# A change to a kernel

A Trainium2 kernel in raw Bass. Each change is traced through the code before it is run; then its result is given, and at the end why.

## The inputs

From the reference program:

~~~python
D_MODEL = 1024
BATCH = 1
SEQ = 256
DEPTH = 2
N_MIXERS = 4
EPS = 1e-6
Q_BLOCK = 128
CHUNK = 128
MLA_HEADS = 8
MLA_NOPE = 128
MLA_ROPE = 64
MLA_V = 128
MLA_Q_LORA = 384
MLA_KV_LORA = 256
ROPE_THETA = 10000.0
DIFF_HEADS = 8
DIFF_HD = D_MODEL // (2 * DIFF_HEADS)
MLSTM_HEADS = 8
MLSTM_QK = D_MODEL // 2 // MLSTM_HEADS
MLSTM_V = D_MODEL // MLSTM_HEADS
RET_HEADS = D_MODEL // 256
RET_QK = 256
RET_V = 2 * D_MODEL // RET_HEADS
FFN_HIDDEN = 2816
CONV_W = 3
DEPTH_2 = 1
HEAD_DIM = 64
MOBA_HEADS = 8
MOBA_BLOCK = 256
MOBA_TOPK = 3
DSA_HEADS = 8
DSA_MAX_TOPK = 256
IDX_HEADS = 8
IDX_DIM = 64
N_GROUPS = 4
EXPERTS_PER_GROUP = 8
N_EXPERTS = N_GROUPS * EXPERTS_PER_GROUP
EXPERT_TOPK = 2
EXPERT_FF = 512
DISPATCH_BLOCK = 256
Q_CHUNK = 128
RMS_EPS = 1e-6
NEG = -1e30
MOBA_WIDTH = MOBA_HEADS * HEAD_DIM
DSA_WIDTH = DSA_HEADS * HEAD_DIM
IDX_SCALE = (IDX_HEADS * IDX_DIM) ** -0.5
IN_COLS = sum(IN_SIZES)
SPLIT_POINTS = tuple(int(v) for v in np.cumsum(IN_SIZES)[:-1])
def setup_inputs(seed=0):
    out = dict(first_inputs(seed))
    for name, value in second_inputs(seed + 1).items():
        if name != "x":
            out[name + "_2"] = value
    return out
def setup_inputs(seed=0):
    import zlib
    import numpy as np
    out = dict(_drawn_inputs(seed))
    spreads = {}
    factors = {'ffn_conv_b': 3.262,
     'diff_subln_g': 3.859,
     'g_mix_2': 4.96,
     'g_ffn_2': 4.033,
     'b_group_2': 8.0,
     'b_expert_2': 8.0,
     'g_final_2': 2.836}
    for name, (base, spread) in spreads.items():
        noise = np.random.default_rng([zlib.crc32(name.encode()), seed]).standard_normal(out[name].shape)
        drawn = base * np.exp(spread * noise) if base else spread * noise
        out[name] = __import__('jax').numpy.asarray(drawn.astype(out[name].dtype))
    for name, factor in factors.items():
        out[name] = (out[name] * factor).astype(out[name].dtype)
    return out
~~~

## The kernel

This version passes the check below. Parts that the changes do not touch are left out, as marked.

~~~python
from contextlib import ExitStack
import numpy as np
import concourse.bass as bass
from concourse import mybir
F32 = mybir.dt.float32
F32R = mybir.dt.float32r
I32 = mybir.dt.int32
ALU = mybir.AluOpType
ACT = mybir.ActivationFunctionType
AX = mybir.AxisListType.X
P = 128
S = 256
NT = S // P
D = 1024
KT = D // P
EPS = 1e-6
NEG = -1e30
QL, KVL = 384, 256
MH, MN, MR = 8, 128, 64
# ... lines 20 to 22 left out
HD_SCALE = float(HD) ** -0.5
F = 2816
FT = F // P
# ... lines 26 to 41 left out
C_ID, C_TRI, C_ONE, C_IOTA = 0, 128, 256, 384
# ... lines 43 to 65 left out
STAGES = {"mla_att": (MH, 1), "diff_att": (DH, 2), "hyb_att": (8, 2)}
QKV = ["q0", "k0", "q1", "k1", "q2", "v0", "k2", "v1", "q3", "v2", "k3", "v3"]
GATES = {1: [0, 1], 2: [2], 3: [3], 4: [4], 5: [5], 6: [6], 7: [7]}
def plan():
    G, A, BANK, TURN = {}, {}, [], []
# ... lines 71 to 78 left out
    def groups(name, n, banks=None):
        G[name] = len(BANK)
        for x in range(n):
            one(banks and banks[x])
# ... lines 83 to 95 left out
        steps, two = STAGES[name]
# ... lines 97 to 122 left out
            groups("par", 3, [4, 5, 6])
        elif s == 6:
            groups("mla_o", 4, [4, 5, 6, 7])
# ... lines 126 to 128 left out
    groups("x2", 4, [0, 1, 2, 3])
    groups("diff_q", 5, [4, 5, 6, 7, 2])
    def diff_beside(s):
        if s in (6, 8, 10):
            groups(f"diff_t{s // 2 - 3}", 1, [2])
        if s in (0, 4):
            groups(f"diff_v{s // 4}", 2, [4, 5])
        elif s in (1, 3, 5):
            groups(f"diff_q{s}", 1, [6])
        elif s == 7:
# ... lines 139 to 145 stand in the diff
    groups("caus", 1, [3])
    def hyb_beside(s):
        if s == 0:
            groups("vb", 2, [2, 4])
# ... lines 150 to 168 left out
def build(nc, A, cst, out):
    G, A_, BANK, TURNS, W = plan()
    ctx = ExitStack()
    with ctx:
        def sb(name, shape, dt=F32):
            return ctx.enter_context(nc.sbuf_tensor(name, shape, dt))
        def sem(name):
            return ctx.enter_context(nc.semaphore(name))
        bank = [ctx.enter_context(nc.psum_tensor(f"bank{b}", [P, 512], F32)) for b in range(8)]
        with nc.sbuf_tensor("raw", [P, RING, PIECE], F32) as raw, \
                nc.sbuf_tensor("parts", [P, PARTS, 2, PIECE], F32R) as both:
            high, low = both[:, :, 0, :], both[:, :, 1, :]
        ring = sb("ring", [P, 3 * RING, HALF])
        cs = sb("cs", [P, C_END])
        prow = sb("prow", [P, 5, P])
# ... lines 184 to 189 stand in the diff
        h = sb("h", [P, NT, D])
        xn = sb("xn", [P, NT, D])
        with nc.sbuf_tensor("xh", [P, KT, S], F32R) as xh, nc.sbuf_tensor("xl", [P, KT, S], F32R) as xl:
            pass
        xspare = sb("xspare", [P, 2 * HALF])
        hh, hl = sb("hh", [P, 4, S], F32R), sb("hl", [P, 4, S], F32R)
        st = sb("st", [P, 64])
# ... lines 197 to 199 left out
        def view(at, n):
            return room[:, at:at + n]
# ... lines 202 to 217 left out
        def duo(x, j, t, k0=0, n=S):
            i = (2 * x + j) % 6
            at = S * t + k0
# ... lines 221 to 223 left out
        cq, ckv = (xh[:, 0:3], xl[:, 0:3]), (xh[:, 3:5], xl[:, 3:5])
        qaT, kaT = r3(view(0, 1024), b=S), r3(view(1024, 1024), b=S)
        qbT, kbT = r3(view(2048, 1024), b=S), r3(view(3072, 1024), b=S)
# ... lines 227 to 232 stand in the diff
        diag = r3(view(7168, NT * P), b=P)
        scale_row = lamp[:, :, :].rearrange("p a b -> p (a b)")
# ... lines 235 to 257 left out
        bank_full = [sem(f"bank_full{b}") for b in range(8)]
        bank_moved = [sem(f"bank_moved{b}") for b in range(8)]
        arrived, second_half = [sem(f"arrived{c}") for c in range(SLOTS)], [sem(f"second_half{x}") for x in range(3)]
        slots_used = sem("slots_used")
        piece_here = [sem(f"piece_here{b}") for b in range(RING)]
        high_ready, low_ready, pieces_used = sem("high_ready"), sem("low_ready"), sem("pieces_used")
        x_high = sem("x_high")
        gpre_here, gpost_here = sem("gpre_here"), sem("gpost_here")
        s_const, s_tables, s_rows, s_x, s_gains, s_mla = (
            sem(n) for n in ("s_const", "s_tables", "s_rows", "s_x", "s_gains", "s_mla"))
# ... lines 268 to 274 stand in the diff
        pair_squares, logged = sem("pair_squares"), sem("logged")
        o_ready, scored, diag_ready = sem("o_ready"), sem("scored"), sem("diag_ready")
        rectified, gate_scaled = sem("rectified"), sem("gate_scaled")
        lam_dots, lam_exps = sem("lam_dots"), sem("lam_exps")
        up_full, centre, conv_done = sem("up_full"), sem("centre"), sem("conv_done")
        conv_step, g_squared, g_inner, tanhed, g_half, hid_high, hid_ready = (
            sem(n) for n in ("conv_step", "g_squared", "g_inner", "tanhed", "g_half", "hid_high", "hid_ready"))
        params_set, ffn_full = sem("params_set"), sem("ffn_full")
        rows_scaled, row_scale, maxima, logits_exp, mask_ready, flag_ready = (
            sem(n) for n in ("rows_scaled", "row_scale", "maxima", "logits_exp", "mask_ready", "flag_ready"))
        sel_ready, xg_full, xg_ready, h1_full, h3_full, silu_ready, hidden_ready = (
            sem(n) for n in ("sel_ready", "xg_full", "xg_ready", "h1_full", "h3_full", "silu_ready", "hidden_ready"))
        hidT_full, hidT_ready, selT_full, selT_ready, y_full, y_high, y_low, pos_step, moe_full = (
            sem(n) for n in ("hidT_full", "hidT_ready", "selT_full", "selT_ready", "y_full", "y_high", "y_low",
                             "pos_step", "moe_full"))
# ... lines 290 to 295 stand in the diff
            eng.wait_ge(bank_moved[BANK[g]], TURNS[g] + 1)
        tail = [(W["end"] - RING + x) % RING for x in range(RING)]
# ... lines 298 to 312 left out
        ident = cs[:, C_ID:C_ID + P]
# ... lines 314 to 323 left out
        HALVES = [(t, q) for q in range(2) for t in range(NT)]
        block = ctx.enter_context(nc.Block())
        @block.sync
        def _(sp):
            def load(p, moves, turn=0):
                if p >= RING:
                    sp.wait_ge(low_ready, p - RING + 1 + TURN * turn)
                for dst, src in moves:
                    sp.dma_start(dst, src).then_inc(piece_here[p % RING], 16)
# ... lines 333 to 339 left out
                    p += 1
            def rows_on(dst, src):
# ... lines 342 to 348 stand in the diff
                    sp.wait_ge(h_ready, 2 * n)
                for g in range(G["mla_down"], G["mla_down"] + 4) if n == 0 else ():
                    moved(sp, g)
                sp.dma_start(gpost[:, :], src.partition_broadcast(P)).then_inc(gpost_here, 16)
            for t in range(NT):
                sp.dma_start(h[:, t, :], A["x"][0, t * P:t * P + P, :]).then_inc(s_x, 16)
            sp.dma_start(cs[:, C_ID:C_ID + P], cst[:, C_ID:C_ID + P]).then_inc(s_const, 16)
# ... lines 356 to 359 left out
            sp.dma_start(cs[:, P:], cst[:, P:]).then_inc(s_tables, 16)
            sp.dma_start(gpost[:, 0:QL], A["mla_q_norm_g"][0].partition_broadcast(P)).then_inc(s_mla, 16)
            sp.dma_start(gpost[:, QL:QL + KVL], A["mla_kv_norm_g"][0].partition_broadcast(P)).then_inc(s_mla, 16)
# ... lines 363 to 365 left out
            for l in range(2):
                for w in range(2):
                    rows_on(prow[44 * w:44 * w + 44, 2 * l, :], A["ffn_conv_w"][l, w])
# ... lines 369 to 375 stand in the diff
            sp.dma_start(br[:, 0:NG], A["b_group_2"][0].partition_broadcast(P)).then_inc(s_gains, 16)
            sp.dma_start(br[:, NG:], A["b_expert_2"][0].partition_broadcast(P)).then_inc(s_gains, 16)
            sp.dma_start(wr[:, :, 0:NG], A["w_group_2"][0].rearrange("(p k) n -> p k n", p=P)).then_inc(s_gains, 16)
            sp.dma_start(wr[:, :, NG:], A["w_expert_2"][0].rearrange("(p k) n -> p k n", p=P)).then_inc(s_gains, 16)
# ... lines 380 to 389 left out
            def ffn(l, behind):
# ... lines 391 to 401 left out
                        ffn_up(b + 9 + 3 * s, l, 8 * i + (7 + 2 * s), i)
                        ffn_down(b + 10 + 3 * s, l, 4 * i + (2 + s), i)
# ... lines 404 to 410 stand in the diff
                n = int(name[1])
                if name[0] == "v":
                    piece = (4 * (n % 2), 4, 2048 + 512 * (n // 2), 512)
                else:
# ... lines 415 to 425 stand in the diff
            weights(W["qi"], w_in, [(0, 3, 3072, 584), (3, 3, 3072, 584), (6, 2, 3072, 584)])
            for name, at in [("qa", 0), ("ka", 512), ("va", 1024), ("qb", 1536), ("kb", 2048), ("vb", 2560)]:
                weights(W[name], w_in[:, at:at + 512], two)
            pre_gains(5, A["g_ffn_2"][0])
# ... lines 430 to 514 left out
        def _(pe):
            owed = [0]
            def behind(ins):
                if owed[0]:
                    ins.then_inc(pieces_used, owed[0])
                owed[0] = 0
            def begin(g):
                if TURNS[g]:
                    pe.wait_ge(bank_moved[BANK[g]], TURNS[g])
                return bank[BANK[g]]
            def end(ins, g):
                ins.then_inc(bank_full[BANK[g]], 1)
            def product(out_, a, b, start, stop):
                first = pe.matmul(out_, a[0], b[0], start=start, stop=False)
                pe.matmul(out_, a[0], b[1], start=False, stop=False)
                return first, pe.matmul(out_, a[1], b[0], start=False, stop=stop)
            def transposes(g, blocks):
                b = begin(g)
                at = 0
                for n, src in enumerate(blocks):
                    rows, cols = src.shape[0], src.shape[1]
                    ins = pe.transpose(b[0:cols, at:at + rows], src, ident[0:rows, 0:rows])
                    if n == 0 and len(blocks) > 1:
                        behind(ins)
                    at += rows
                end(ins, g)
            def x_transposed(name, site):
                for q in range(2):
                    for t in range(NT):
                        pe.wait_ge(xn_ready, 4 * site + 2 * q + t + 1)
# ... lines 545 to 560 stand in the diff
                k_all = k_all or sum(k_counts)
                k0 = k_from
                for n, ks in enumerate(k_counts):
# ... lines 564 to 566 left out
                    for ct in sorted(cols, key=lambda ct: group[ct]):
                        c, t = ct
                        at = sum(widths[:c])
                        if k0 == 0:
                            begin(group[ct])
                        for k in range(ks):
                            k_tile(k0 + k)
                            first, ins = product(bank[BANK[group[ct]]][:, 0:widths[c]],
# ... lines 575 to 582 left out
            def by_feature(g, ws, x, kt):
                b = begin(g)
                for n, w in enumerate(ws):
                    for k in range(kt):
                        k_tile(k)
                        first, ins = product(b[:, n * S:n * S + S], [y[:, k] for y in w], [y[:, k, :] for y in x],
# ... lines 589 to 680 left out
            def keys_values(n, p):
# ... lines 682 to 686 left out
                for t in range(NT):
                    b = begin(g + 2 + t)
                    for k in range(2):
                        _, ins = product(b[:, :].rearrange("p (h d) -> p h d", d=MN),
# ... lines 691 to 707 left out
            def mla_beside(s):
# ... lines 709 to 712 left out
                    keys_values(1, W["up"] + 5)
# ... lines 714 to 723 stand in the diff
                return ({0: [G["mla_q0"], G["mla_qrt0"], *range(G["mla_kv0"], G["mla_kv0"] + 4)],
# ... lines 725 to 733 left out
            def ffn(l):
                b = W[f"ffn{l}"]
                n0 = l * FT
                def up(p, j, turn=0):
                    pe.wait_ge(low_ready, p + 1 + TURN * turn)
                    w = [y[:, p % PARTS, :].rearrange("p (k a n) -> p k a n", a=2, n=P) for y in (high, low)]
                    for a in range(2):
                        for k in range(KT):
                            k_tile(k)
                            first, ins = product(bank[j % 4][:, a * S:a * S + S], [y[:, k, a, :] for y in w],
                                                 [y[:, k, :] for y in X], k == 0, k == KT - 1)
                            behind(first)
                    ins.then_inc(up_full, 1)
                    owed[0] += 1
# ... lines 748 to 764 stand in the diff
                for m in range(1, 3):
# ... lines 766 to 768 left out
                with pe.Fori(0, 2) as i:
                    for s in range(4):
                        up(b + 8 + 3 * s, 6 + 2 * s, i)
                        up(b + 9 + 3 * s, 7 + 2 * s, i)
# ... lines 773 to 782 stand in the diff
                by_feature(g, [[y[:, :, P * x:P * x + P] for y in w] for x in range(2)], X, KT)
# ... lines 784 to 810 left out
            square_out("diff_o", W["diff_wo"], X, 2, 1)
            outputs_transposed(3)
# ... lines 813 to 822 stand in the diff
                for t in range(NT):
# ... lines 824 to 846 left out
            for hd in range(8):
                b = begin(G["index"] + hd)
                at = 64 * (hd % 2)
# ... lines 850 to 941 left out
            for m in range(4):
                moved(pe, G["pb"] + m)
                by_token(G["hyb_o"], W["wout"] + m, ((xh[:, 4:8], xl[:, 4:8]), (hh, hl))[m // 2], [2], [512, 512],
                         lambda c, t: 2 * t + c, 2 * m, KT, x_from=4 * (m // 2))
            pe.wait_ge(s_gains, 16 * 5)
# ... lines 947 to 953 stand in the diff
                    if k % 4 == 0:
                        moved(pe, (G["x5b"] if t else G["x5"]) + k // 4)
                    ins = pe.matmul(b[:, 0:NG + NE], xT[:, k, t * P:t * P + P], wr[:, k, :], start=k == 0, stop=k == KT - 1)
# ... lines 957 to 1070 left out
        def _(act):
            ready = [0]
            def high_of(p, n=PIECE, turn=0):
# ... lines 1074 to 1076 left out
                act.activation(high[:, p % PARTS, 0:n], raw[:, p % RING, 0:n], ACT.Copy).then_inc(high_ready, 1)
            def split(last):
                while ready[0] <= min(last, W["end"] - 1):
                    high_of(ready[0], WIDTH[ready[0]])
                    ready[0] += 1
# ... lines 1082 to 1095 stand in the diff
            loads = [0]
            def load_table(func):
                loads[0] += 1
                act.activation(eps_t[:, loads[0]:loads[0] + 1], eps_t[:, 0:1], func)
            def copy(g, dst, src, func=ACT.Copy, scale=1.0):
                full(act, g)
                act.activation(dst, src, func, scale=scale).then_inc(bank_moved[BANK[g]], 1)
            def high_part(g, dst, src, scale=1.0):
                full(act, g)
                act.activation(dst, src, ACT.Copy, scale=scale).then_inc(x_high, 1)
            def high_tiles(name, order, n, first=0, scale=1.0, tiles=None):
                for x, (t, q) in list(enumerate(order))[tiles or slice(None)]:
# ... lines 1108 to 1123 stand in the diff
            def ffn_banks(l):
                return [(4 + n, lambda e, n=n: e.wait_ge(ffn_full, 4 * l + n + 1)) for n in range(4)]
# ... lines 1126 to 1228 left out
            def ffn(l):
                b = W[f"ffn{l}"]
                n0 = l * FT
# ... lines 1232 to 1236 left out
                with act.Fori(0, 2) as i:
                    for s in range(4):
                        for x in range(2):
# ... lines 1240 to 1245 left out
                            else:
                                highs = [lambda: high_of(p + 2, turn=i), lambda: None]
# ... lines 1248 to 1259 stand in the diff
                copy(g, view(512 * int(name[1]) + 2048 * (name[0] == "k"), 512), bank[BANK[g]][:, :],
                     scale=HD_SCALE if name[0] == "k" else 1.0)
# ... lines 1262 to 1277 left out
            def head_out(g, hd, b):
                if hd % 2:
                    full(act, g)
                    for x in range(4):
                        at = 2 * (hd - 1) + x
# ... lines 1283 to 1286 left out
                    act.activation(r, ss_o[:, 2 * hd - 2:2 * hd + 2], ACT.Ln, bias=eps_t[:, 0:1],
                                   scale=1.0 / P).then_inc(logged, 1)
                    act.wait_ge(logged, hd // 2 + 1)
                    act.activation(r, r, ACT.Exp, scale=-0.5).then_inc(guessed, 1)
            attention("diff_att", True, head_out, diff_beside)
            load_table(ACT.Abs_reciprocal_sqrt)
            split(W["diff_wo"] + 5)
# ... lines 1294 to 1304 stand in the diff
            split(W["qa"] + 3)
            copy(G["row"], scale_row, bank[BANK[G["row"]]][:, 0:S])
            for t in range(NT):
                tiles(G["qi_t"] + t, qiT, t, 4)
# ... lines 1309 to 1325 left out
            steps = STAGES["hyb_att"][0]
            sc, tr, ou = A_["hyb_att"]
            for s in range(steps + 3):
                c = s % 2
                split(W["vb"] + (used[s - 1] if s else 0) + 3)
                if s < steps:
                    act.wait_ge(neg_max, heads_done[0] + s + 1)
                    for j in range(2):
                        for t in range(NT):
                            act.activation(duo(s, j, t), sc_sb[:, c, j, t, :], ACT.Exp, bias=att[:, 1, c, j, t:t + 1],
                                           scale=-1.0, accum_out=att[:, 2, c, j, t:t + 1]).then_inc(exped, 1)
# ... lines 1337 to 1411 left out
        def _(dve):
            steps = [0]
            def link(ins):
                steps[0] += 1
                ins.then_inc(vec, 1)
                dve.wait_ge(vec, steps[0])
            def refined(dst, src, width=D, n=2):
                v2, a = ([st[:, at + x:at + x + 1] for x in range(n)] for at in (32, 48))
                y = [dst[:, x:x + 1] for x in range(n)]
                for x in range(n):
                    ins = dve.tensor_scalar(v2[x], src[:, x:x + 1], -0.5 / width, -0.5 * EPS, ALU.mult, ALU.add)
                link(ins)
                guesses[0] += 1
                dve.wait_ge(guessed, guesses[0])
                for x in range(n):
                    ins = dve.tensor_scalar(a[x], y[x], y[x], v2[x], ALU.mult, ALU.mult)
                link(ins)
                for x in range(n):
                    ins = dve.tensor_scalar(y[x], a[x], 1.5, y[x], ALU.add, ALU.mult)
                link(ins)
            guesses = [0]
            def spread(ap, *shape):
                return ap.unsqueeze(len(ap.shape)).to_broadcast([P, *shape])
            def blocks(ap, n):
                return ap[:, 0:n * P].rearrange("p (a b) -> p a b", b=P)
            x_parts = [0]
            def low_part(g, low_, high_, src, scale=None):
                x_parts[0] += 1
                dve.wait_ge(x_high, x_parts[0])
# ... lines 1441 to 1444 left out
                ins.then_inc(bank_moved[BANK[g]], 1)
            def low_tiles(name, order, n, first=0, scale=None):
                for i, (t, q) in enumerate(order):
# ... lines 1448 to 1497 stand in the diff
                    moved(dve, rotations[-2])
                return rt[:, len(rotations) % 2]
            def rope(g, t, nh, moves, off=0):
# ... lines 1501 to 1503 left out
                src = x.rearrange("p (h two d) -> p h two d", two=2, d=32)
                t2 = swapped[:, 0:nh * HD].rearrange("p (h two d) -> p h two d", two=2, d=32)
                cb = cos[:, t, :].unsqueeze(1).to_broadcast([P, nh, HD])
                scale = st[:, 28 + t:29 + t]
# ... lines 1508 to 1519 left out
            def rotated_queries(n):
# ... lines 1521 to 1524 left out
                src = bank[BANK[g]][:, 0:2 * P]
# ... lines 1526 to 1613 left out
            def mla_beside(s):
                if s in (0, 1):
                    rotated_queries(s + 2)
                elif s == 4:
                    for l in range(2):
                        g = G["par"] + l
                        full(dve, g)
                        dve.tensor_copy(convT[:, l].rearrange("p a b c -> p (a b c)"),
# ... lines 1622 to 1632 stand in the diff
                for a in range(2):
                    ins = dve.scalar_tensor_tensor(x[a][:, 1:S], u[a][:, 0:S - 1], par(0, a), x[a][:, 1:S],
                                                   ALU.mult, ALU.add)
# ... lines 1636 to 1647 left out
                dve.scalar_tensor_tensor(hh[:, b, :], u[0], 0.5, x[1], ALU.mult, ALU.mult).then_inc(hid_high, 1)
                dve.wait_ge(hid_high, n + 1)
                dve.tensor_tensor(hl[:, b, :], u[1], hh[:, b, :], ALU.subtract).then_inc(hid_ready, 1)
            def ffn(l):
                for j in range(6):
                    tile(l * FT + j, j % 4, lambda w, a: convT[:, l, w, a, j:j + 1])
                with dve.Fori(0, 2) as i:
                    dve.tensor_copy(cpar[:, :, :, :], convT[:, l, :, :, bass.ds(8 * i + 6, 8)]).then_inc(params_set, 1)
                    dve.wait_ge(params_set, i + (2 * l + 1))
                    for x in range(8):
# ... lines 1658 to 1664 stand in the diff
            lp = scratch[:, 0:2 * HD].rearrange("p (a d) -> p a d", a=2)
            link(dve.tensor_tensor(lp, lv[:, :, 0, :], lv[:, :, 1, :], ALU.mult))
            dve.tensor_reduce(st[:, 10:12], lp, AX, ALU.add).then_inc(lam_dots, 1)
# ... lines 1668 to 1686 left out
            def diff_beside(s):
                if s in (5, 7, 9, 11):
                    outputs_scaled((s - 5) // 2)
                elif s in (6, 8, 10):
# ... lines 1691 to 1701 stand in the diff
            ins.then_inc(diag_ready, 1)
# ... lines 1703 to 1800 left out
            for m in range(4):
# ... lines 1802 to 1807 left out
                dve.tensor_tensor(x, x, tanh_of[0][:, 512 * m:512 * m + 512], ALU.add).then_inc(gate_scaled, 1)
                hi, lo = (y[m // 2][:, 2 * (m % 2):2 * (m % 2) + 2, :].rearrange("p a b -> p (a b)") for y in mixed)
                low_part(g, lo, hi, x, 0.5)
            for t in range(NT):
                for hf in range(2):
                    g = G["hyb_o"] + 2 * t + hf
                    full(dve, g)
                    x = h[:, t, 512 * hf:512 * hf + 512]
                    dve.tensor_tensor(x, x, bank[BANK[g]][:, :], ALU.add).then_inc(bank_moved[BANK[g]], 1)
# ... lines 1817 to 1823 stand in the diff
            dve.memset(two_of, 3e38)
            dve.tensor_scalar(w4, cs[:, C_IOTA:C_IOTA + NG], -1.0, float(NG), ALU.mult, ALU.add)
            dve.wait_ge(h_squares, 2 * 5 + 2)
            refined(st[:, 16:18], st[:, 0:2])
            dve.tensor_copy(st[:, 22:24], st[:, 16:18]).then_inc(row_scale, 1)
            for t in range(NT):
                g = G["router1"] if t else G["router"]
                full(dve, g)
                dve.scalar_tensor_tensor(lg[:, t, :], bank[BANK[g]][:, 0:NG + NE], st[:, 16 + t:17 + t], br[:, :],
                                         ALU.mult, ALU.add).then_inc(bank_moved[BANK[g]], 1)
# ... lines 1834 to 1960 left out
~~~

## The check

Each version is built for the chip and then run in the instruction-level simulator with its race detector on. The run must end, and the outputs must be finite and agree with the reference within bounds. A version can fail by a data race, a semaphore race, a deadlock, NaN or inf, wrong values, a read of memory that it has not written, or a refusal by the build. The simulator fills memory that was never written with NaN and refuses most reads of bytes that still belong to an earlier tile.

## Change 1, to the kernel above

~~~diff
--- before.py
+++ after.py
@@ -139,7 +139,10 @@
             groups("diff_o", 4, [4, 5, 6, 7])
     attention("diff_att", diff_beside, ([0, 1, 7], 2, 3), paired=True)
     groups("diff_t3", 1, [2])
-    for name, n in [("x3", 4), ("x4", 4), ("qi", 4), ("row", 1), ("qa", 2), ("qi_t", 2),
+    groups("x3", 4)
+    groups("x4", 4, [0, 1, 2, 3])
+    groups("qi", 4, [0, 1, 2, 3])
+    for name, n in [("row", 1), ("qa", 2), ("qi_t", 2),
                     ("ki_t", 1), ("ka", 2), ("qa_t", 2), ("index", 8), ("va", 2), ("ka_t", 2), ("qb", 2), ("kb", 2),
                     ("qb_t", 2)]:
         groups(name, n)
@@ -184,6 +187,7 @@
         subT = sb("subT", [P, 1])
         convT = sb("convT", [P, 2, 4, 2, FT])
         gpre, gpost = sb("gpre", [P, D]), sb("gpost", [P, D])
+        gcol = sb("gcol", [P, 4 * KT])
         wr = sb("wr", [P, KT, NG + NE])
         br = sb("br", [P, NG + NE])
         lamp = sb("lamp", [P, 4, HD])
@@ -227,6 +231,7 @@
         va, vb = r3(view(6144, 1024), b=512), r3(view(7168, 1024), b=512)
         qiT, kiT = qrT, krT
         score = sb("score", [P, NT, S])
+        spread_r = score[:, :, 0:P]
         selm = r3(prow[:, 0:4, :].rearrange("p a b -> p (a b)"), b=S)
         work = [score[:, :, :], selm]
         tanh_of = [view(4096, 2048), view(0, 2048)]
@@ -268,7 +273,7 @@
         vec = sem("vec")
         h_ready, h_squares = sem("h_ready"), sem("h_squares")
         eps_set, sums_ready, guessed = sem("eps_set"), sem("sums_ready"), sem("guessed")
-        xn_ready, scales_ready = sem("xn_ready"), sem("scales_ready")
+        xn_ready, scales_ready, spread_ready = sem("xn_ready"), sem("scales_ready"), sem("spread_ready")
         down_squares = sem("down_squares")
         post_squares = sem("post_squares")
         neg_max, exped, probs = sem("neg_max"), sem("exped"), sem("probs")
@@ -290,6 +295,8 @@
         last_added, last_squares, last_sums, gained = (
             sem(n) for n in ("last_added", "last_squares", "last_sums", "gained"))
         out_ready, stored = [sem(f"out_ready{t}") for t in range(NT)], sem("stored")
+        def gain_of(site, k):
+            return gcol[:, KT * (site - 1) + k:KT * (site - 1) + k + 1]
         def full(eng, g):
             eng.wait_ge(bank_full[BANK[g]], TURNS[g] + 1)
         def moved(eng, g):
@@ -342,7 +349,7 @@
                 sp.dma_start(dst, src.rearrange("(r m) -> r m", m=P)).then_inc(s_rows, 16)
             def pre_gains(n, src):
                 if n:
-                    sp.wait_ge(xn_ready, 4 * n)
+                    sp.wait_ge(xn_ready, 4)
                 sp.dma_start(gpre[:, :], src.partition_broadcast(P)).then_inc(gpre_here, 16)
             def post_gains(n, src):
                 if n:
@@ -369,7 +376,8 @@
                 rows_on(prow[0:44, 1 + 2 * l, :], A["ffn_conv_w"][l, 2])
                 rows_on(prow[44:88, 1 + 2 * l, :], A["ffn_conv_b"][l])
             rows_on(prow[0:1, 4, :], A["diff_subln_g"][0])
-            pre_gains(1, A["norm_g"][0, 2])
+            for x, src in enumerate((A["norm_g"][0, 2], A["norm_g"][1, 0], A["norm_g"][1, 2], A["g_mix_2"][0])):
+                rows_on(prow[1 + KT * x:1 + KT * x + KT, 4, :], src)
             post_gains(0, A["norm_g"][0, 1])
             sp.dma_start(lamp[:, :, :].rearrange("p a b -> p (a b)"),
                          A["diff_lambda"][0].rearrange("a b -> (a b)").partition_broadcast(P)).then_inc(s_gains, 16)
@@ -404,7 +412,6 @@
                 ffn_down(b + 32, l, 10)
             square(W["mla_wo"], A["mla_w_o"][0])
             def behind0():
-                pre_gains(2, A["norm_g"][1, 0])
                 post_gains(1, A["norm_g"][0, 3])
             ffn(0, behind0)
             for x, name in enumerate(QKV):
@@ -415,11 +422,9 @@
                     piece = (0, 8, 1024 * (name[0] == "k") + 256 * n, 256)
                 weights(W["qkv"] + x, A["diff_w_qkv"][0], [piece])
                 if x == 4:
-                    pre_gains(3, A["norm_g"][1, 2])
                     post_gains(2, A["norm_g"][1, 1])
             square(W["diff_wo"], A["diff_w_o"][0])
             def behind1():
-                pre_gains(4, A["g_mix_2"][0])
                 post_gains(3, A["norm_g"][1, 3])
             ffn(1, behind1)
             w_in = A["w_in_2"][0]
@@ -545,16 +550,34 @@
                         transposes(G[name] + 2 * q + t, [xn[:, t, P * k:P * k + P] for k in range(4 * q, 4 * q + 4)])
                 for t in range(NT):
                     moved(pe, G[name] + t)
-                late.extend([G[name] + 2, G[name] + 3])
+                late.extend([(4, G[name] + 2), (4, G[name] + 3)])
+            def h_transposed(name, site, scaled):
+                b = [begin(G[name] + q) for q in range(4)]
+                for t in range(NT):
+                    if scaled:
+                        pe.wait_ge(spread_ready, 2 * (site - 1) + t + 1)
+                    else:
+                        pe.wait_ge(h_ready, 2 * (site - 1) + t + 1)
+                    for k in range(KT):
+                        at = S * (k % 2) + P * t
+                        dst, src = b[k // 2][:, at:at + P], h[:, t, P * k:P * k + P]
+                        if scaled:
+                            ins = pe.matmul(dst, src, spread_r[:, t], start=True, stop=True)
+                        else:
+                            ins = pe.transpose(dst, src, ident)
+                        if t == 0 and k == 0:
+                            behind(ins)
+                        if t and k % 2:
+                            end(ins, G[name] + k // 2)
+                late.extend([(2 * q, G[name] + q) for q in range(4)])
             def keep_clock(n, b, x=xh):
                 for _ in range(n):
                     pe.matmul(b[:, :], x[:, 0, 0:P], x[:, 0:2, :], start=True, stop=True)
-            WAIT = 32
+            WAIT = 16
             late = []
             def k_tile(k):
-                if k == 4:
-                    while late:
-                        moved(pe, late.pop(0))
+                while late and late[0][0] <= k:
+                    moved(pe, late.pop(0)[1])
             def by_token(g0, p0, x, k_counts, widths, order=None, k_from=0, k_all=None, x_from=0):
                 cols = [(c, t) for c in range(len(widths)) for t in range(NT)]
                 group = {ct: g0 + (order(*ct) if order else n) for n, ct in enumerate(cols)}
@@ -714,10 +737,10 @@
                 elif s == 3:
                     rotated_queries(3)
                 elif s == 4:
-                    pe.wait_ge(s_rows, 9 * 16)
+                    pe.wait_ge(s_rows, 13 * 16)
                     for l in range(2):
                         transposes(G["par"] + l, [prow[0:88, 2 * l, :], prow[0:88, 1 + 2 * l, :]])
-                    transposes(G["par"] + 2, [prow[0:1, 4, :]])
+                    transposes(G["par"] + 2, [prow[0:1 + 4 * KT, 4, :]])
                 elif s in (6, 8, 10):
                     mla_out(s // 2 - 3)
             def mla_ready(s):
@@ -748,17 +771,19 @@
                 def down(p, j, n, turn=0, start=False, stop=False):
                     pe.wait_ge(low_ready, p + 1 + TURN * turn)
                     w = parts(p, 2, D)
-                    for x in range(2):
-                        pe.wait_ge(hid_ready, n + (n0 + 1 + x))
-                        for t in range(NT):
-                            for hf in range(2):
-                                first, ins = product(bank[4 + 2 * t + hf][:, :],
-                                                     [y[:, (j + x) % 4, t * P:t * P + P] for y in (hh, hl)],
-                                                     [y[:, x, 512 * hf:512 * hf + 512] for y in w],
-                                                     start and x == 0, stop and x == 1)
-                                behind(first)
-                                if stop and x == 1:
-                                    ins.then_inc(ffn_full, 1)
+                    each = [(x, t, hf) for x in range(2) for t in range(NT) for hf in range(2)]
+                    if stop:
+                        each = [(x, t, hf) for t in range(NT) for x in range(2) for hf in range(2)]
+                    for i, (x, t, hf) in enumerate(each):
+                        if not any(x == y for y, _, _ in each[:i]):
+                            pe.wait_ge(hid_ready, n + (n0 + 1 + x))
+                        first, ins = product(bank[4 + 2 * t + hf][:, :],
+                                             [y[:, (j + x) % 4, t * P:t * P + P] for y in (hh, hl)],
+                                             [y[:, x, 512 * hf:512 * hf + 512] for y in w],
+                                             start and x == 0, stop and x == 1)
+                        behind(first)
+                        if stop and x == 1:
+                            ins.then_inc(ffn_full, 1)
                     owed[0] += 1
                 up(b, 0)
                 up(b + 1, 1)
@@ -773,10 +798,10 @@
                         down(b + 10 + 3 * s, 4 + 2 * s, 8 * i + (4 + 2 * s), i)
                 down(b + 32, FT - 2, FT - 2, stop=True)
             keep_clock(WAIT, begin(G["x1"]))
-            x_transposed("x1", 1)
+            h_transposed("x1", 1, True)
             ffn(0)
             keep_clock(WAIT, bank[3])
-            x_transposed("x2", 2)
+            h_transposed("x2", 2, True)
             def two_heads(g, p):
                 pe.wait_ge(low_ready, p + 1)
                 w = parts(p, KT, 256)
@@ -813,10 +838,10 @@
             moved(pe, G["diff_t3"])
             square_out("diff_o", W["diff_wo"], X, 3, 1)
             keep_clock(WAIT, begin(G["x3"]))
-            x_transposed("x3", 3)
+            h_transposed("x3", 3, True)
             ffn(1)
-            keep_clock(WAIT, bank[3])
-            x_transposed("x4", 4)
+            keep_clock(WAIT // 4, bank[3])
+            h_transposed("x4", 4, False)
             def columns(name):
                 by_token(G[name], W[name], X, [4, 4], [512])
             def rotated(name):
@@ -947,7 +972,7 @@
             pe.wait_ge(s_tables, 16)
             for t in range(NT):
                 for q in range(2):
-                    pe.wait_ge(xn_ready, 4 * 5 + 2 * t + q + 1)
+                    pe.wait_ge(xn_ready, 4 + 2 * t + q + 1)
                     transposes((G["x5b"] if t else G["x5"]) + q, [xn[:, t, P * k:P * k + P] for k in range(4 * q, 4 * q + 4)])
                 b = begin(G["router1"] if t else G["router"])
                 for k in range(KT):
@@ -1082,14 +1107,19 @@
             def squares(dst, src, junk, done, scale=1.0):
                 act.activation(junk, src, ACT.Square, scale=scale, accum_out=dst).then_inc(done, 1)
             def h_sums(site, dst=16, junk=None):
+                by_tile = 0 < site < 4
                 for t in range(NT):
                     if site == 0:
                         act.wait_ge(s_x, 32)
                     else:
                         act.wait_ge(h_ready, 2 * (site - 1) + t + 1)
                     squares(st[:, t:t + 1], h[:, t, :], xn[:, t, :] if junk is None else view(junk + D * t, D), h_squares)
-                act.wait_ge(h_squares, 2 * site + 2)
-                guess(st[:, dst:dst + 2], st[:, 0:2], D)
+                    if by_tile:
+                        act.wait_ge(h_squares, 2 * site + t + 1)
+                        guess(st[:, 28 + t:29 + t], st[:, t:t + 1], D)
+                if not by_tile:
+                    act.wait_ge(h_squares, 2 * site + 2)
+                    guess(st[:, dst:dst + 2], st[:, 0:2], D)
             def guess(dst, sums, width):
                 act.activation(dst, sums, ACT.Abs_reciprocal_sqrt, bias=eps_t[:, 0:1],
                                scale=1.0 / width).then_inc(guessed, 1)
@@ -1108,16 +1138,23 @@
                     g = G[name] + x
                     high_part(g, xh[:, first + n * q:first + n * q + n, t * P:t * P + P],
                               bank[BANK[g]][:, 0:n * P].rearrange("p (a b) -> p a b", b=P), scale)
+            def high_chunks(name, site):
+                for k in range(KT):
+                    g = G[name] + k // 2
+                    full(act, g)
+                    act.activation(xh[:, k, :], bank[BANK[g]][:, S * (k % 2):S * (k % 2) + S], ACT.Copy,
+                                   scale=gain_of(site, k)).then_inc(x_high, 1)
             def tiles(g, dst, t, n, scale=1.0):
                 copy(g, dst[:, 0:n, t * P:t * P + P], bank[BANK[g]][:, 0:n * P].rearrange("p (a b) -> p a b", b=P), scale=scale)
             def out_sums(banks):
                 for n, (b, wait) in enumerate(banks):
                     wait(act)
-                    if n == 0:
+                    squares(st[:, 2 + n:3 + n], bank[b][:, :], view(6400 + 512 * n, 512), post_squares)
+                    if n % 2:
+                        t = n // 2
                         outs_done[0] += 1
-                    squares(st[:, 2 + n:3 + n], bank[b][:, :], view(6400 + 512 * n, 512), post_squares)
-                act.wait_ge(sums_ready, outs_done[0])
-                guess(st[:, 16:18], st[:, 18:20], D)
+                        act.wait_ge(sums_ready, outs_done[0])
+                        guess(st[:, 16 + t:17 + t], st[:, 18 + t:19 + t], D)
             outs_done = [0]
             def group_banks(g0):
                 return [(BANK[g0 + n], lambda e, g=g0 + n: full(e, g)) for n in range(4)]
@@ -1248,12 +1285,12 @@
                             tile(8 * i + (n0 + 6 + j), (6 + j) % 4, lambda w, a: cpar[:, w, a, j:j + 1], *highs)
                 ready[0] = b + 3 * FM + 2
             h_sums(1)
-            high_tiles("x1", HALVES, 4)
+            high_chunks("x1", 1)
             ffn(0)
             load_table(ACT.Abs_reciprocal_sqrt)
             out_sums(ffn_banks(0))
             h_sums(2)
-            high_tiles("x2", HALVES, 4)
+            high_chunks("x2", 2)
             act.wait_ge(lam_dots, 1)
             act.activation(st[:, 12:14], st[:, 10:12], ACT.Exp).then_inc(lam_exps, 1)
             def two_heads(g, name):
@@ -1294,11 +1331,11 @@
             outputs_high(3)
             out_sums(group_banks(G["diff_o"]))
             h_sums(3)
-            high_tiles("x3", HALVES, 4)
+            high_chunks("x3", 3)
             ffn(1)
             load_table(ACT.Abs_reciprocal_sqrt)
             out_sums(ffn_banks(1))
-            high_tiles("x4", HALVES, 4)
+            high_chunks("x4", 4)
             h_sums(4, 28, 8448)
             split(W["qi"] + 4)
             act.wait_ge(scales_ready, 2)
@@ -1448,50 +1485,76 @@
                     g = G[name] + i
                     x = [y[:, first + n * q:first + n * q + n, t * P:t * P + P] for y in (xl, xh)]
                     low_part(g, x[0], x[1], blocks(bank[BANK[g]], n), scale)
-            def normed(site, by_rows=False):
+            def low_chunks(name, site):
+                for k in range(KT):
+                    g = G[name] + k // 2
+                    x_parts[0] += 1
+                    dve.wait_ge(x_high, x_parts[0] + (1 - k % 2))
+                    ins = dve.scalar_tensor_tensor(xl[:, k, :], bank[BANK[g]][:, S * (k % 2):S * (k % 2) + S],
+                                                   gain_of(site, k), xh[:, k, :], ALU.mult, ALU.subtract)
+                    if k % 2:
+                        ins.then_inc(bank_moved[BANK[g]], 1)
+            def scales(site):
                 dve.wait_ge(h_squares, 2 * site + 2)
-                refined(st[:, 16:18], st[:, 0:2])
-                dve.wait_ge(gpre_here, 16 * (site + 1))
+                refined(st[:, 28:30], st[:, 0:2])
+                dve.tensor_copy(st[:, 30:32], st[:, 28:30]).then_inc(scales_ready, 1)
+            def x_gained(name, site):
+                dve.wait_ge(gpre_here, 16)
                 for t, q in HALVES:
-                    x = slice(512 * q, 512 * q + 512)
-                    if by_rows:
-                        dst = blocks(xn[:, t, x], 4)
-                        src, g = (y.rearrange("p (d k) -> p k d", k=KT)[:, 4 * q:4 * q + 4, :] for y in (h[:, t, :], gpre[:, :]))
-                    else:
-                        dst, src, g = xn[:, t, x], h[:, t, x], gpre[:, x]
-                    dve.scalar_tensor_tensor(dst, src, st[:, 16 + t:17 + t], g, ALU.mult, ALU.mult).then_inc(xn_ready, 1)
-            def x_transposed(name, site):
-                normed(site)
-                low_tiles(name, HALVES, 4)
-            def x_gained(name, site):
-                dve.wait_ge(gpre_here, 16 * (site + 1))
-                for t, q in HALVES:
-                    dve.wait_ge(*((h_ready, 2 * (site - 1) + t + 1) if site else (s_x, 32)))
+                    dve.wait_ge(s_x, 32)
                     x = slice(512 * q, 512 * q + 512)
                     dve.tensor_tensor(xn[:, t, x], h[:, t, x], gpre[:, x], ALU.mult).then_inc(xn_ready, 1)
                 low_tiles(name, HALVES, 4)
-                dve.wait_ge(h_squares, 2 * site + 2)
-                refined(st[:, 28:30], st[:, 0:2])
-                dve.tensor_copy(st[:, 30:32], st[:, 28:30]).then_inc(scales_ready, 1)
-            def post(site, banks, ring_groups):
-                dve.wait_ge(gpost_here, 16 * (site + 1))
-                for n, b in enumerate(banks):
-                    t, hf = divmod(n, 2)
-                    dve.wait_ge(post_squares, 4 * site + n + 1)
-                    ins = dve.tensor_tensor(xn[:, t, 512 * hf:512 * hf + 512], bank[b][:, :],
-                                            gpost[:, 512 * hf:512 * hf + 512], ALU.mult)
+                scales(site)
+            def half_of(t, src):
+                steps[0] += 1
+                dve.tensor_scalar(st[:, 32 + t:33 + t], src, -0.5 / D, -0.5 * EPS, ALU.mult, ALU.add).then_inc(vec, 1)
+            def root_of(t, y):
+                guesses[0] += 1
+                dve.wait_ge(guessed, guesses[0])
+                dve.wait_ge(vec, steps[0])
+                a = st[:, 48 + t:49 + t]
+                link(dve.tensor_scalar(a, y, y, st[:, 32 + t:33 + t], ALU.mult, ALU.mult))
+                link(dve.tensor_scalar(y, a, 1.5, y, ALU.add, ALU.mult))
+            def turned_over(site, banks, ring_groups):
+                def gained_half(t, hf):
+                    b = banks[2 * t + hf]
+                    dve.wait_ge(post_squares, 4 * site + 2 * t + hf + 1)
+                    x = slice(512 * hf, 512 * hf + 512)
+                    ins = dve.tensor_tensor(xn[:, t, x], bank[b][:, :], gpost[:, x], ALU.mult)
                     ins.then_inc(bank_moved[b] if ring_groups else vec, 1)
-                if not ring_groups:
-                    steps[0] += 4
-                sums = st[:, 2:6].rearrange("p (t h) -> p t h", h=2)
-                dve.tensor_tensor(st[:, 18:20], sums[:, :, 0], sums[:, :, 1], ALU.add).then_inc(sums_ready, 1)
-                dve.wait_ge(sums_ready, site + 1)
-                refined(st[:, 16:18], st[:, 18:20])
-                for g in ring_groups or []:
-                    moved(dve, g)
-                for t in range(NT):
+                    if not ring_groups:
+                        steps[0] += 1
+                def summed(t):
+                    dve.wait_ge(post_squares, 4 * site + 2 * t + 2)
+                    dve.tensor_tensor(st[:, 18 + t:19 + t], st[:, 2 + 2 * t:3 + 2 * t], st[:, 3 + 2 * t:4 + 2 * t],
+                                      ALU.add).then_inc(sums_ready, 1)
+                    dve.wait_ge(sums_ready, 2 * site + t + 1)
+                    half_of(t, st[:, 18 + t:19 + t])
+                def residual(t):
+                    root_of(t, st[:, 16 + t:17 + t])
+                    for g in (ring_groups or [])[2 * t:2 * t + 2]:
+                        moved(dve, g)
                     dve.scalar_tensor_tensor(h[:, t, :], xn[:, t, :], st[:, 16 + t:17 + t], h[:, t, :],
                                              ALU.mult, ALU.add).then_inc(h_ready, 1)
+                dve.wait_ge(gpost_here, 16 * (site + 1))
+                gained_half(0, 0)
+                gained_half(0, 1)
+                summed(0)
+                residual(0)
+                gained_half(1, 0)
+                summed(1)
+                gained_half(1, 1)
+                residual(1)
+            def spread_roots(site):
+                for t in range(NT):
+                    dve.wait_ge(h_squares, 2 * site + t + 1)
+                    half_of(t, st[:, t:t + 1])
+                    root_of(t, st[:, 28 + t:29 + t])
+                    dve.tensor_scalar(spread_r[:, t], ident, st[:, 28 + t:29 + t], None, ALU.mult).then_inc(spread_ready, 1)
+            def x_transposed(name, site):
+                spread_roots(site)
+                low_chunks(name, site)
             rotations = []
             def turned():
                 if len(rotations) > 1:
@@ -1622,11 +1685,12 @@
                                         bank[BANK[g]][:, 0:8 * FT]).then_inc(bank_moved[BANK[g]], 1)
                     g = G["par"] + 2
                     full(dve, g)
+                    dve.tensor_copy(gcol[:, :], bank[BANK[g]][:, 1:1 + 4 * KT])
                     dve.tensor_copy(subT[:, :], bank[BANK[g]][:, 0:1]).then_inc(bank_moved[BANK[g]], 1)
             attention("mla_att", output=lambda g, hd, b: low_part(g, xl[:, hd, :], xh[:, hd, :], b[:, 0:S]), beside=mla_beside)
             for g in range(G["par"], G["par"] + 3):
                 moved(dve, g)
-            post(0, [BANK[G["mla_o"] + n] for n in range(4)], range(G["mla_o"], G["mla_o"] + 4))
+            turned_over(0, [BANK[G["mla_o"] + n] for n in range(4)], range(G["mla_o"], G["mla_o"] + 4))
             def tile(n, b, par):
                 x, u = [fbuf[b][a] for a in range(2)], [bank[b][:, a * S:a * S + S] for a in range(2)]
                 dve.wait_ge(centre, 2 * n + 2)
@@ -1658,7 +1722,7 @@
                         tile(8 * i + (l * FT + 6 + x), (6 + x) % 4, lambda w, a: cpar[:, w, a, x:x + 1])
             x_transposed("x1", 1)
             ffn(0)
-            post(1, range(4, 8), None)
+            turned_over(1, range(4, 8), None)
             x_transposed("x2", 2)
             dve.wait_ge(s_gains, 5 * 16)
             lv = lamp[:, :, :].rearrange("p (a b) d -> p a b d", b=2)
@@ -1691,11 +1755,12 @@
                     outputs_low(s // 2 - 3)
             attention("diff_att", lambda s: (dist, 2.0 ** -(s + 1.0)), beside=diff_beside)
             outputs_low(3)
-            post(2, [BANK[G["diff_o"] + n] for n in range(4)], range(G["diff_o"], G["diff_o"] + 4))
+            turned_over(2, [BANK[G["diff_o"] + n] for n in range(4)], range(G["diff_o"], G["diff_o"] + 4))
             x_transposed("x3", 3)
             ffn(1)
-            post(3, range(4, 8), None)
-            x_gained("x4", 4)
+            turned_over(3, range(4, 8), None)
+            low_chunks("x4", 4)
+            scales(4)
             rows = [G["qi"] + 2 * c + t for c in range(2) for t in range(NT)]
             for t in range(NT):
                 ins = dve.tensor_scalar(diag[:, t], ident, st[:, 28 + t:29 + t], None, ALU.mult)
@@ -1817,7 +1882,7 @@
                 moved(dve, G["hyb_o"] + 2 * t)
                 moved(dve, G["hyb_o"] + 2 * t + 1)
                 dve.tensor_copy(st[:, 24:25], h[:, t, 0:1]).then_inc(h_ready, 1)
-                dve.wait_ge(gpre_here, 16 * 6)
+                dve.wait_ge(gpre_here, 32)
                 for q in range(2):
                     src, gain = (y.rearrange("p (d k) -> p k d", k=KT)[:, 4 * q:4 * q + 4, :] for y in (h[:, t, :], gpre[:, :]))
                     dve.tensor_tensor(blocks(xn[:, t, 512 * q:512 * q + 512], 4), src, gain, ALU.mult).then_inc(xn_ready, 1)
~~~

### Trace

1. Hunks in order.
- plan: x4 and qi pinned to banks 0-3; x3 stays unpinned.
- New `gcol` [P,32]; `spread_r` = `score[:, :, 0:P]`; new semaphore `spread_ready`; `gain_of`.
- SP: `pre_gains` waits `xn_ready` 4; four gain rows go into prow rows 1-32 of slab 4; gains 1-4 are no longer loaded into `gpre`.
- PE: `h_transposed`; `late` holds (k, group) pairs; WAIT is 16; the `s_rows` wait is 13*16; `down` is reordered when `stop`; the router's `xn_ready` base is 4.
- ACT: per-tile `guess` in `h_sums` and `out_sums`; `high_chunks`.
- DVE: `low_chunks`, `scales`, `half_of`, `root_of`, `turned_over`, `spread_roots`; the gcol copy; router `gpre_here` 32.

2. Gains. Old `s_rows` loads: 4 (two l, two w), plus 4, plus 1, which is 9; four more make 13, as waited. Each 1024 vector becomes 8 rows of 128. Row 1+8x+k transposes to column 1+8x+k, and `gcol` takes columns 1:33, so `gain_of(site,k)` is column 8(site-1)+k, elements 128k to 128k+127. The order norm_g[0,2], [1,0], [1,2], g_mix_2 matches sites 1-4. The gcol copy has no increment; the subT copy behind it on the same engine increments `bank_moved`, and DVE then waits `moved` for par. Does ACT see gcol? ACT reaches `high_chunks` through bank_full from PE, which waited `spread_ready` from DVE. Ordered.

3. gpre. Site 0 reads it and raises `xn_ready` to 4. The next load waits 4 and raises `gpre_here` to 32, which the router awaits. Further `xn_ready` increments come only after that, and PE waits 5..8 for them. Counts agree.

4. The diagonal matmul. `pe.matmul(dst, src, spread_r[:, t])` gives h_block.T @ diag(r), the scaled transpose; TensorE computes lhsT.T @ rhs. All operands are fp32. Destination columns for k=0: 0-127 (t=0), 128-255 (t=1); for k=1: 256-383, 384-511; k=7 lies in the fourth bank. Does `start=True` at t=1 damage t=0? The Trainium skill's PSUM page says the flag clears written bits of the bank and not its data, and nothing accumulates here. `end` fires at t=1 with k odd, once per bank, after all four blocks.

5. spread_ready. Site 1 waits 1, 2; site 2 waits 3, 4; site 3 waits 5, 6; DVE increments twice per site. `score` is rewritten at site 2 only after PE's site 1 reads: bank_full, then ACT's x_high, then DVE's `low_chunks` wait. `ident` reaches DVE through earlier PE transposes that needed it. Printed lines put scoring use of `score` after these sites; left-out uses are not visible.

6. High and low chunks. Could ACT and DVE meet in one bank? For k=0, x_parts=n+1 and the wait is n+2; for k=1, x_parts=n+2 and the wait is n+2. Thus DVE touches a bank only after both ACT reads. At k=6, 7 the wait is n+8. The increment of `bank_moved` comes at odd k, once per group. DVE reads one PSUM tensor plus SBUF operands, which is legal; the values are g*x minus the rounded part.

7. `late`. k=0 waits group 0, k=2 group 1, k=4 group 2, k=6 group 3. Each covers the two chunks about to be read, and after x1 and x3 all are popped in the first `up`, before any Fori. Does `up(b, 0)` overwrite bank 0 too early, now that groups 0 and 1 are not both awaited first? With banks [0,1,2,3], group 0 is bank 0 and is awaited at k=0. x2 is pinned so. The x1 plan and the allocator are left out; the pins of x4 and qi beside an unpinned x3 suit a ring that gives x3 banks 0-3. That remains a small uncertainty.

8. x4 and qi. PE waits `h_ready` 7 and 8. After 7, DVE may still be reading down banks 6 and 7, but x4 writes only banks 0-3. After 8 all down banks are drained, so later use of 4-7 is ordered. qi's `begin` on bank 0 waits x4 group 0's move; low_chunks does not depend on qi, so no cycle. With three-tile pieces, k=2 awaits group 1 and k=4, k=6 the others.

9. `down` with stop. Order: (x0,t0,hf0/1), (x1,t0), (x0,t1), (x1,t1). `hid_ready` is awaited at the first x=0 and first x=1. `ffn_full` increments run t0hf0, t0hf1, t1hf0, t1hf1, matching n+1 in `ffn_banks`.

10. The handshake of `out_sums` with `turned_over`. At site 1: ACT does squares 5 and 6, then awaits sums_ready 3. DVE awaits 5 and 6, sums, raises 3, and waits for the guess; ACT guesses tile 0, then squares 7 and 8 and awaits 4. DVE's gained_half(1,0) awaits 7, summed(1) awaits 8 and raises 4. No cycle. DVE reads bank n only after ACT's square of it. Final site 3: sums_ready 7 and 8.

11. Vector links. In the unringed form residual(1) waits vec at a count that includes half_of(1) and gained_half(1,1), so xn and st[32+t] have landed. In the ringed form `moved` for two groups per tile covers xn. Both ops of `root_of` are linked. `spread_roots` writes after the linked root.

12. Guess order. ACT: two post guesses, then t=0, t=1 of `h_sums`. DVE: residual 0, 1, then root_of 0, 1. At site 4, ACT does high_chunks, squares, one guess; DVE does low_chunks, then scales, which awaits h_squares 10. `scales_ready` reaches 2 there, as ACT waits.

13. WAR on xn, h and gpost. ACT's junk squares write xn[:, t] after h_ready for t, when DVE's read is complete; DVE's next gained_half follows its h_squares waits. h is rewritten after PE's reads have passed through bank_full. gpost reloads wait h_ready 2n, behind every gained half.

14. Keep-clock and pieces. `behind` fires on the first t=0 block, `end` only at t=1, so no instruction carries both. keep_clock reads xh before ACT's rewrite, which awaits later PE results. SBUF growth is 128 bytes per partition.

15. The riskiest new access is `up` into bank 0 with only the first group awaited; `late.extend([(2 * q, G[name] + q) for q in range(4)])` closes it for x2, and for x1 and x3 if they lie in banks 0-3. No printed line yields a failure, so a pass is forecast.

Verdict before the run: it passes the check (chance of passing: 84 in 100).

### Result

The version passed the check. It also gave the right result on a Trainium2 chip.

## Why change 1 passed

A near version failed with a data race:

~~~text
PsumBankConflict: PSUM bank conflict (core 0): DVE READ(bank4) and the earlier Activation READ(bank4) both use PSUM bank 4, partitions 0-31, and nothing orders them: the earlier instruction is Activation instruction #96 and engine DVE is only synchronized with Activation instructions through #95.
Prior Instruction I-9261 : ACT Activation wait:S[bank_full4]>=8 out=[dt.float32r@xh_set+256:[[2048, 128], [1, 256]]] in=[dt.float32@bank4_set+256:[[512, 128], [1, 256]], 0, dt.float32@gcol_set+1:[[32, 128], [1, 1]], 0] func=ActivationFunctionType.Copy  update:S[x_high]++1
[cut]
~~~

From that version to this one:

~~~diff
--- before.py
+++ after.py
@@ -1490,5 +1490,5 @@
                     g = G[name] + k // 2
                     x_parts[0] += 1
-                    dve.wait_ge(x_high, x_parts[0])
+                    dve.wait_ge(x_high, x_parts[0] + (1 - k % 2))
                     ins = dve.scalar_tensor_tensor(xl[:, k, :], bank[BANK[g]][:, S * (k % 2):S * (k % 2) + S],
                                                    gain_of(site, k), xh[:, k, :], ALU.mult, ALU.subtract)
~~~

Each x bank now holds two k chunks, so ScalarE reads it twice in `high_chunks` and VectorE twice in `low_chunks`. The rule comes from the Trainium skill's PSUM page and from the message: two engines may not touch one PSUM bank and quadrant at once, two reads at disjoint columns included. Waiting only for the matching high part would not suffice.

With n the count before a site, the even chunk makes `x_parts` n+1 and the wait `x_parts[0] + (1 - k % 2)` is n+2. Both ScalarE reads of the bank have then completed before VectorE's first. The odd chunk waits n+2 too, and the last pair waits n+8.

The near version waited `x_parts[0]`, which is n+1 for the even chunk. Its message names a VectorE read of bank4 against Activation instruction #96, with VectorE synchronized only through #95. The printed ScalarE instruction reads `bank4_set+256`, writes `xh_set+256` and uses `gcol_set+1`: site 1, k=1. The VectorE read is not printed but is likely the k=0 one, since only that wait differs.

Before the change `high_part` ran once per group, so waiting for that one increment ordered the bank. Running the near version on a chip: not run.

The trace in hindsight. The forecast was right. Step 6 decided it: it asked whether ScalarE and VectorE meet in one bank and counted waits n+2, n+2 and n+8, all correct.

Step 7 is false in tying `up(b, 0)` to "x2 is pinned so", and step 15 in saying the `late` line "closes it for x2". `ffn`, and so `up`, follows x1 and x3; after x2 come the diff heads. Naming `up` into bank 0 as the riskiest access also missed that the near version broke where step 6 looked.

Step 7, with the allocator left out, guessed x3's banks from the pins of x4 and qi, and step 15 left x1 conditional. The message puts x1's k=1 in bank4, outside banks 0-3. The pass settles the bank doubt for the simulator.

To carry over. When a change packs two chunks into one PSUM bank and two engines drain it, check that any two accesses of theirs to one quadrant of that bank are ordered, as here by the second engine's first read waiting for the first engine's last access, not merely for the chunk it needs.
